# Transformer layer: token mixing, memory attention, product-key experts, layer norms

A Trainium2 kernel in raw Bass, and a series of changes to it. Each change is traced through the code, then its result is given.

Three blocks run in turn: a front block, a block that computes product-key scores, and `peer_block`, where 128 down tiles (the first four multiplied already at the end of the scores block) and 128 up tiles pass through four slots of `raw`, `w_hi` and `w_lo`. SP loads a tile into `raw`, the Scalar engine copies its high part into `w_hi`, GPSIMD subtracts to get `w_lo`, and the Tensor engine forms three products for each part of a tile; `raw_full`, `hi_done`, `split_done` and `tile_done` order these steps. Meanwhile the Vector engine picks the top experts and builds one-hot factors, from which the Tensor engine forms the gate matrices that the Scalar engine copies into `gmat`, for three token blocks. Activations and gates go through the DRAM tensors `act_d` and `gate_d` and come back as `act_u` and `gate_u`, whose product feeds the up tiles. The fourth token block, `GB`, is served by gathered expert rows, and a final layer norm writes `out`.

## The inputs

The reference program's inputs, by name, type and shape:

~~~text
x: float32 [1, 512, 1024]
mem: float32 [1, 256, 1024]
w_in: float32 [1, 1024, 2560]
b_in: float32 [1, 2560]
sgu_g: float32 [1, 4, 128]
sgu_b: float32 [1, 4, 128]
w_spatial: float32 [1, 4, 128, 128]
b_spatial: float32 [1, 4, 128]
conv_w: float32 [1, 3, 1, 512]
w_mix_out: float32 [1, 1024, 1024]
ln1_g: float32 [1, 1024]
ln1_b: float32 [1, 1024]
w_xq: float32 [1, 1024, 1024]
w_xkv: float32 [1, 1024, 2048]
w_xo: float32 [1, 1024, 1024]
ln2_g: float32 [1, 1024]
ln2_b: float32 [1, 1024]
w_pq: float32 [1, 1024, 2048]
sub_keys: float32 [1, 8, 2, 128, 128]
w_down: float32 [1, 16384, 1024]
w_up: float32 [1, 16384, 1024]
ln3_g: float32 [1, 1024]
ln3_b: float32 [1, 1024]
~~~

## The kernel

This version passes the check below. Parts that the changes do not touch are left out, as marked.

~~~python
import concourse.bass as bass
from concourse import mybir
from contextlib import ExitStack
F32 = mybir.dt.float32
F32R = mybir.dt.float32r
BF16 = mybir.dt.bfloat16
F16 = mybir.dt.float16
U32 = mybir.dt.uint32
ALU = mybir.AluOpType
ACT = mybir.ActivationFunctionType
AX = mybir.AxisListType
P = 128
D = 1024
S = 512
M = 256
KC = D // P
TB = S // P
MB = M // P
AH = 4
XH = 4
XD = D // XH
PH = 8
NK = 128
NS = 2 * PH
TOPK = 16
EPS = 1e-5
ALPHA = 2.0 ** 0.25
HALF = D // 2
NEG = -3.0e38
U_K, U_VA, U_CONV, U_UA, U_MIX, U_V, U_XQ, U_XO, FRONT_UNITS = 0, 8, 12, 24, 28, 36, 44, 52, 60
LN1_ORDER = (2, 3, 0, 1)
RING = 4
class Count:
    def __init__(self, sem):
        self.sem, self.n = sem, 0
    def up(self, ins):
        ins.then_inc(self.sem, 1)
        self.n += 1
        return self.n
def held(eng, sem, value, passed):
    eng.wait_ge(sem, value)
    eng.sem_inc(passed, 1)
class Ring:
    def __init__(self, nc, ctx, name, t, units):
        self.nc, self.units, self.raw, self.w_hi, self.w_lo = nc, units, t["raw"], t["w_hi"], t["w_lo"]
        self.raw_full = [ctx.enter_context(nc.semaphore(f"{name}_raw_full{i}")) for i in range(RING)]
        self.hi_done = ctx.enter_context(nc.semaphore(f"{name}_hi_done"))
        self.split_done = ctx.enter_context(nc.semaphore(f"{name}_split_done"))
    def load_first(self, sp, s):
        sp.dma_start(self.raw[:, s, :], self.units[s]).then_inc(self.raw_full[s], 16)
    def high_first(self, act, s):
        act.wait_ge(self.raw_full[s], 16)
        self.nc.scalar.activation(self.w_hi[:, s, :], self.raw[:, s, :], ACT.Copy).then_inc(self.hi_done, 1)
    def low_first(self, pool, s):
        pool.wait_ge(self.hi_done, s + 1)
        self.nc.gpsimd.tensor_tensor(self.w_lo[:, s, :], self.raw[:, s, :], self.w_hi[:, s, :].bitcast(F32),
                                     ALU.subtract).then_inc(self.split_done, 1)
def front_block(nc, t, units, ring, next_ring):
    b_hi, b_lo, ps, ident = t["b_hi"], t["b_lo"], t["ps"], t["ident"]
    ctx = ExitStack()
    with ctx:
        def sb(name, shape, dt=F32):
            return ctx.enter_context(nc.sbuf_tensor(name, shape, dt))
        def sem(name):
            return ctx.enter_context(nc.semaphore(name))
# ... lines 66 to 124 left out
        def _(sp):
            sp.dma_start(kt[:], t["mem_t"]).then_inc(mem_full, 16)
            for u in range(RING):
                sp.dma_start(raw[:, u, :], units[u]).then_inc(raw_full[u], 16)
            sp.dma_start(xt_raw[:], t["x_t"]).then_inc(x_full, 16)
            with sp.Fori(1, FRONT_UNITS // RING) as r:
                for s in range(RING):
                    sp.wait_ge(split_done, RING * r + (s + 1 - RING))
                    sp.dma_start(raw[:, s, :], units[bass.ds(RING * r + s, 1)].rearrange("o p n -> (o p) n")
                                 ).then_inc(raw_full[s], 16)
            sp.wait_ge(x1_ready, TB)
            sp.dma_start(lng[:], t["ln2_g"].partition_broadcast(P)).then_inc(ln2_full, 16)
            sp.dma_start(lnb[:], t["ln2_b"].partition_broadcast(P)).then_inc(ln2_full, 16)
            for s in range(RING):
                sp.wait_ge(split_done, FRONT_UNITS + (s + 1 - RING))
                next_ring.load_first(sp, s)
            sp.wait_ge(x2_ready, TB)
            sp.dma_start(t["x2_d"].rearrange("b p d -> p b d"), xres[:]).then_inc(t["x2_stored"], 16)
        @block.gpsimd
        def _(pool):
            def split_low(r, s):
                u = RING * r + s
                held(pool, hi_done, u + 1, passed_pool)
                nc.gpsimd.tensor_tensor(w_lo[:, s, :], raw[:, s, :], w_hi[:, s, :].bitcast(F32),
                                        ALU.subtract).then_inc(split_done, 1)
            with pool.Fori(0, U_VA // RING) as r:
                for s in range(RING):
                    split_low(r, s)
            pool.wait_ge(par_full, 16 * 8)
            nc.gpsimd.affine_select(out=wst[:], in_=wst[:], pattern=[[0, AH], [1, P]], compare_op=ALU.is_ge,
                                    fill=0.0, base=0, channel_multiplier=-1).then_inc(ws_ready, 1)
            with pool.Fori(U_VA // RING, FRONT_UNITS // RING) as r:
                for s in range(RING):
                    split_low(r, s)
            for s in range(RING):
                pool.wait_ge(unit_done, FRONT_UNITS + (s + 1 - RING))
                next_ring.low_first(pool, s)
        @block.scalar
        def _(act):
            highs = iter(range(FRONT_UNITS))
            def high_parts(until):
                for u in highs:
                    s = u % RING
                    act.wait_ge(raw_full[s], 16 * (u // RING) + 16)
                    if u >= RING:
                        act.wait_ge(unit_done, u - RING + 1)
                    nc.scalar.activation(w_hi[:, s, :], raw[:, s, :], ACT.Copy).then_inc(hi_done, 1)
                    if u + 1 == until:
                        return
# ... lines 174 to 186 left out
            high_parts(U_VA + RING)
            act.dma_start(xres[:], t["x_tok"]).then_inc(xres_full, 16)
            act.dma_start(lng[:], t["ln1_g"].partition_broadcast(P)).then_inc(ln1_full, 16)
            act.dma_start(lnb[:], t["ln1_b"].partition_broadcast(P)).then_inc(ln1_full, 16)
            high_parts(U_VA + 4 + RING)
            for b in range(TB):
                act.wait_ge(va_in, b + 1)
                nc.scalar.activation(tok[:, b, :], tok[:, b, :], ACT.Gelu).then_inc(va_gelu, 1)
            act.wait_ge(var_ready, 1)
            nc.scalar.activation(sd[:], vc[:], ACT.Sqrt).then_inc(sd_ready, 1)
            for j in range(4):
                high_parts(U_CONV + 3 * (j + 1) + RING)
# ... lines 199 to 208 left out
            high_parts(U_MIX + KC + RING + 2)
            act.wait_ge(var_ready, 2)
            nc.scalar.activation(sd[:, 0:TB], vc[:, 0:TB], ACT.Sqrt).then_inc(sd_ready, 1)
            high_parts(U_V + KC + RING)
            for b in range(TB):
# ... lines 214 to 223 left out
            def probs_high(b):
                act.wait_ge(p_tr, b + 1)
                nc.scalar.activation(b_hi[:, :, b * P:(b + 1) * P],
                                     ps[:, 2 * b:2 * b + 2, :].rearrange("p a (c j) -> p (a c) j", j=P),
                                     ACT.Copy).then_inc(p_hi, 1)
# ... lines 229 to 244 left out
            for s in range(RING):
                act.wait_ge(unit_done, FRONT_UNITS + (s + 1 - RING))
                next_ring.high_first(act, s)
            act.wait_ge(var_ready, 3)
            nc.scalar.activation(sd[:, 0:TB], vc[:, 0:TB], ACT.Sqrt).then_inc(sd_ready, 1)
            for b in range(TB):
                act.wait_ge(x2_tr, b + 1)
# ... lines 252 to 255 left out
        def _(pe):
            def mm3(out, l_hi, l_lo, r_hi, r_lo, start, stop):
                nc.tensor.matmul(out, l_hi, r_hi, start=start, stop=False)
                nc.tensor.matmul(out, l_hi, r_lo, start=False, stop=False)
                return nc.tensor.matmul(out, l_lo, r_hi, start=False, stop=stop)
            def by_token(u0, n, banks, x_hi_, x_lo_, order, first=0, part_ready=None, blockwise=False):
                for i in range(n):
                    k = (first + i) % n
                    pe.wait_ge(split_done, u0 + i + 1)
                    if part_ready is not None:
                        pe.wait_ge(part_ready, i + 1)
# ... lines 267 to 275 left out
            def by_channel(u, bank, x_hi_, x_lo_, tokens=S):
                pe.wait_ge(split_done, u + 1)
                s = u % RING
                for k in range(KC):
                    c = slice(k * P, (k + 1) * P)
                    last = mm3(ps[:, bank, 0:tokens], w_hi[:, s, c], w_lo[:, s, c], x_hi_[:, k, :], x_lo_[:, k, :],
                               k == 0, k == KC - 1)
                last.then_inc(unit_done, 1)
# ... lines 284 to 288 left out
            for u in range(4):
                pe.wait_ge(split_done, U_VA + u + 1)
                s = (U_VA + u) % RING
                for i in range(2):
# ... lines 293 to 373 left out
        def _(dve):
            step, added = Count(dve_step), Count(res_added)
            def done():
                dve.wait_ge(dve_step, step.n)
            def inv_std(n, turn):
                done()
                nc.vector.tensor_scalar(vc[:, 0:n], mv[:, 0:n, 1], EPS, None, ALU.add).then_inc(var_ready, 1)
                dve.wait_ge(sd_ready, turn)
                step.up(nc.vector.reciprocal(rc[:, 0:n], sd[:, 0:n]))
                done()
# ... lines 384 to 392 left out
                def statistics(b, ready):
                    dve.wait_ge(res_added, ready)
                    for h in range(2):
                        step.up(nc.vector.bn_stats(bst[:, 2 * b + h, :], xres[:, b, h * HALF:(h + 1) * HALF]))
# ... lines 397 to 419 left out
            def low_part(lo_, hi_, src, sem_):
                nc.vector.tensor_tensor(lo_, src, hi_.bitcast(F32), ALU.subtract).then_inc(sem_, 1)
            dve.wait_ge(mem_hi, 1)
            low_part(mem_t_lo, mem_t_hi, kt[:], mem_split)
# ... lines 424 to 454 left out
            def y_low(n):
                dve.wait_ge(yhi_done, n + 1)
                low_part(b_lo[:, (4 + n) % 8, :], b_hi[:, (4 + n) % 8, :], y_t[:, n % 2, :], y_split)
# ... lines 458 to 511 left out
            def probs_low(b):
                dve.wait_ge(p_hi, b + 1)
                tk = slice(b * P, (b + 1) * P)
                low_part(b_lo[:, :, tk], b_hi[:, :, tk],
                         ps[:, 2 * b:2 * b + 2, :].rearrange("p a (c j) -> p (a c) j", j=P), p_split)
# ... lines 517 to 525 left out
            for b in range(TB):
# ... lines 527 to 529 left out
                for h in range(XH):
                    nc.vector.tensor_scalar(probs[:, b % 2, h, :], probs[:, b % 2, h, :], rs[:, b, h:h + 1], None,
                                            ALU.mult).then_inc(*((p_ready, 1) if h == XH - 1 else (dve_step, 1)))
                    step.n += h < XH - 1
                if b + 2 < TB:
# ... lines 535 to 547 left out
def top_subkeys(nc, k, step, done, s, scores):
# ... lines 549 to 559 left out
    for b in range(TB):
        step(nc.vector.max_index(place[:, s, b, 8:16], best[:, s, b, 8:16], rest[:, b, :]))
def top_experts(nc, step, done, k, b, between):
    top, flat, fi, fif, ab = k["top"], k["flat"], k["fi"], k["fif"], k["ab"]
    c0, c1 = k["c0"], k["c1"]
    vs, isd = (x[:, bass.ds(b, 1)].rearrange("p o (h s) i -> p (o h) s i", s=2) for x in (k["v16"], k["i16"]))
    shape = [P, PH, TOPK, TOPK]
    step(nc.vector.tensor_tensor(c0.rearrange("p h (i j) -> p h i j", i=TOPK),
                                 vs[:, :, 0, :].unsqueeze(3).broadcast_to(shape),
                                 vs[:, :, 1, :].unsqueeze(2).broadcast_to(shape), ALU.add))
    done()
    for h in range(PH):
        step(nc.vector.max(top[:, h, 0:8], c0[:, h, :]))
    done()
    for h in range(PH):
        step(nc.vector.max_index(flat[:, h, 0:8], top[:, h, 0:8], c0[:, h, :]))
        step(nc.vector.match_replace(c1[:, h, :], top[:, h, 0:8], c0[:, h, :], NEG))
    done()
    for h in range(PH):
        step(nc.vector.max(top[:, h, 8:16], c1[:, h, :]))
        if h % 4 == 3:
            between()
    done()
    nc.vector.tensor_tensor(k["ex"][:], top[:], top[:, :, 0:1].broadcast_to([P, PH, TOPK]),
                            ALU.subtract).then_inc(k["exp_in"], 1)
    for h in range(PH):
        step(nc.vector.max_index(flat[:, h, 8:16], top[:, h, 8:16], c1[:, h, :]))
        if h % 4 == 3:
            between()
    done()
    step(nc.vector.tensor_single_scalar(fi[:, 0], flat[:], 4, ALU.logical_shift_right))
    step(nc.vector.tensor_single_scalar(fi[:, 1], flat[:], TOPK - 1, ALU.bitwise_and))
    done()
    step(nc.vector.tensor_copy(fif[:], fi[:]))
    done()
    pk = [x.rearrange("p h (k i) -> p h k i", k=TOPK) for x in (c0, c1)]
    for side in range(2):
        step(nc.vector.tensor_tensor(pk[side], fif[:, side].unsqueeze(3).broadcast_to(shape),
                                     k["iota"][:, 0:TOPK].unsqueeze(1).unsqueeze(1).broadcast_to(shape), ALU.is_equal))
    done()
    for side in range(2):
        step(nc.vector.tensor_tensor(pk[side], pk[side], isd[:, :, side, :].unsqueeze(2).broadcast_to(shape), ALU.mult))
    done()
    for side in range(2):
        step(nc.vector.tensor_reduce(ab[:, side], pk[side], AX.X, ALU.add))
    done()
def gates(nc, step, done, k, out):
    step(nc.vector.tensor_reduce(k["gsum"][:], k["ex"][:], AX.X, ALU.add))
    done()
    step(nc.vector.reciprocal(k["gsum"][:], k["gsum"][:]))
    done()
    step(nc.vector.tensor_tensor(out, k["ex"][:], k["gsum"][:].unsqueeze(2).broadcast_to([P, PH, TOPK]), ALU.mult))
def scores_block(nc, t, units, ring, next_ring):
    b_hi, b_lo, ps = t["b_hi"], t["b_lo"], t["ps"]
    ctx = ExitStack()
    with ctx:
        def sb(name, shape, dt=F32):
            return ctx.enter_context(nc.sbuf_tensor(name, shape, dt))
        def sem(name):
            return ctx.enter_context(nc.semaphore(name))
# ... lines 620 to 634 left out
        def _(sp):
            sp.wait_ge(t["x2_stored"], 16)
            sp.dma_start(skt[:], t["skt"]).then_inc(skt_full, 16)
            with sp.Fori(1, rounds) as r:
                for s in range(RING):
                    sp.wait_ge(split_done, RING * r + (s + 1 - RING))
                    sp.dma_start(raw[:, s, :], units[bass.ds(RING * r + s, 1)].rearrange("o p n -> (o p) n")
                                 ).then_inc(raw_full[s], 16)
            for s in range(RING):
                sp.wait_ge(split_done, NS + (s + 1 - RING))
                next_ring.load_first(sp, s)
            for s in range(RING):
                sp.wait_ge(next_ring.split_done, s + 1)
                sp.dma_start(raw[:, s, :], next_ring.units[RING + s]).then_inc(next_ring.raw_full[s], 16)
        @block.gpsimd
        def _(pool):
            def split_low(r, s):
                u = RING * r + s
                held(pool, hi_done, u + 1, passed_pool)
                nc.gpsimd.tensor_tensor(w_lo[:, s, :], raw[:, s, :], w_hi[:, s, :].bitcast(F32),
                                        ALU.subtract).then_inc(split_done, 1)
            with pool.Fori(1, rounds) as r:
                for s in range(RING):
                    split_low(r, s)
            for s in range(RING):
                pool.wait_ge(unit_done, NS + (s + 1 - RING))
                next_ring.low_first(pool, s)
        @block.tensor
        def _(pe):
            def queries(r, s):
                u = RING * r + s
                pe.wait_ge(split_done, u + 1)
                for k in range(KC):
                    c = slice(k * P, (k + 1) * P)
                    nc.tensor.matmul(ps[:, s, :], w_hi[:, s, c], b_hi[:, k, :], start=k == 0, stop=False)
                    nc.tensor.matmul(ps[:, s, :], w_hi[:, s, c], b_lo[:, k, :], start=False, stop=False)
                    last = nc.tensor.matmul(ps[:, s, :], w_lo[:, s, c], b_hi[:, k, :], start=False, stop=k == KC - 1)
                last.then_inc(unit_done, 1)
            def scores(r, s, first=False):
                u = RING * r + s
                pe.wait_ge(qs_ready, u + 1)
                if not first:
                    pe.wait_ge(sc_ready, u - (RING - 1))
                for b in range(TB):
                    last = nc.tensor.matmul(ps[:, 4 + s, b * P:(b + 1) * P], qs[:, s, b * P:(b + 1) * P],
                                            skt[:, bass.ds(u, 1), :].rearrange("p o n -> p (o n)"),
                                            start=True, stop=True, skip_group_check=True)
                last.then_inc(ss_done, 1)
            queries(0, 0)
            pe.wait_ge(skt_full, 16)
            for s in range(1, RING):
                queries(0, s)
                scores(0, s - 1, first=True)
            queries(1, 0)
            scores(0, RING - 1, first=True)
            for s in range(1, RING):
                queries(1, s)
                scores(1, s - 1)
            with pe.Fori(2, rounds) as r:
                for s in range(RING):
                    queries(r, s)
                    scores(r if s else r - 1, (s - 1) % RING)
            scores(rounds - 1, RING - 1)
            for s in range(RING):
                pe.wait_ge(next_ring.split_done, s + 1)
                pe.wait_ge(qs_ready, NS + (s + 1 - RING))
                down_tile(nc, t, next_ring, s).then_inc(t["down_done"], 1)
        @block.scalar
        def _(act):
            def high_part(r, s):
                u = RING * r + s
                act.wait_ge(raw_full[s], 16 * r + 16)
                act.wait_ge(unit_done, u - (RING - 1))
                nc.scalar.activation(w_hi[:, s, :], raw[:, s, :], ACT.Copy).then_inc(hi_done, 1)
            def queries_out(r, s, first):
                u = RING * r + s
                act.wait_ge(unit_done, u + 1)
                if not first:
                    act.wait_ge(ss_done, u - (RING - 1))
                nc.scalar.activation(qs[:, s, :], ps[:, s, :], ACT.Copy).then_inc(qs_ready, 1)
            for s in range(RING):
                high_part(1, s)
                queries_out(0, s, True)
            with act.Fori(1, rounds - 1) as r:
                for s in range(RING):
                    high_part(r + 1, s)
                    queries_out(r, s, False)
            for s in range(RING):
                queries_out(rounds - 1, s, False)
                next_ring.high_first(act, s)
        @block.vector
        def _(dve):
            steps = Count(dve_step)
            def done():
                dve.wait_ge(dve_step, steps.n)
            with dve.Fori(0, rounds) as r:
                dve.sem_clear(dve_step)
                steps.n = 0
                for s in range(RING):
                    dve.wait_ge(ss_done, RING * r + (s + 1))
                    nc.vector.tensor_copy(sc[:, s], ps[:, 4 + s, :].rearrange("p (b n) -> p b n", b=TB)
                                          ).then_inc(sc_ready, 1)
                    held(dve, sc_ready, RING * r + (s + 1), passed_dve)
                    top_subkeys(nc, k, steps.up, done, s, sc[:, s])
                    done()
                    unit = bass.ds(RING * r + s, 1)
                    steps.up(nc.vector.tensor_copy(t["v16"][:, :, unit, :].rearrange("p b o n -> p b (o n)"),
                                                   k["best"][:, s]))
                    steps.up(nc.vector.tensor_copy(t["i16"][:, :, unit, :].rearrange("p b o n -> p b (o n)"),
                                                   k["place"][:, s]))
                done()
DB = TB - 1
DT = DB * P
GB = TB - 1
HK = PH * TOPK
TILES = NK
RT = 8
RJ = 4
GSCALE = 2.0 ** 15
W4 = RING
ACTS = 4
ROWS = 4
LEAD = 12
BLOCK_TILES = 32
CHOICE_TILES = 16
ROUNDS = P // RT
PIECES = 16
PB = NK // PIECES
XB = 6
def down_tile(nc, t, ring, s):
    out, b_hi, b_lo = t["ps"][:, s, 0:DT], t["b_hi"], t["b_lo"]
    for c in range(KC):
        w = slice(c * P, (c + 1) * P)
        nc.tensor.matmul(out, ring.w_hi[:, s, w], b_hi[:, c, 0:DT], start=c == 0, stop=False)
        nc.tensor.matmul(out, ring.w_hi[:, s, w], b_lo[:, c, 0:DT], start=False, stop=False)
        last = nc.tensor.matmul(out, ring.w_lo[:, s, w], b_hi[:, c, 0:DT], start=False, stop=c == KC - 1)
    return last
def dot_steps():
# ... lines 773 to 781 left out
def peer_block(nc, t, out, ring):
    b_hi, b_lo, ps, ident = t["b_hi"], t["b_lo"], t["ps"], t["ident"]
    ctx = ExitStack()
    with ctx:
        def sb(name, shape, dt=F32):
            return ctx.enter_context(nc.sbuf_tensor(name, shape, dt))
        def sem(name):
            return ctx.enter_context(nc.semaphore(name))
# ... lines 790 to 822 left out
        def h_slot(of, s):
            return of[:, DB * (s % 2):DB * (s % 2) + DB, DT:] if s < 2 else of[:, DB * (s % 2):DB * (s % 2) + DB, 0:P]
# ... lines 825 to 847 left out
        def _(sp):
            def load(u):
                sp.wait_ge(split_done, u - W4 + 1)
                src = t["down_t"][u] if u < TILES else t["up_t"][u - TILES]
                sp.dma_start(raw[:, u % W4, :], src).then_inc(raw_full[u % W4], 16)
            def load_gated(j):
                if j >= W4:
                    sp.wait_ge(h_ready, j - W4 + 1)
                sp.wait_ge(act_stored[j % ACTS], 16 * (j // ACTS) + 16)
                sp.dma_start(act_u[:, j % W4, :], t["act_d"][j]).then_inc(ag_full[j % W4], 16)
                sp.dma_start(gate_u[:, j % W4, :], t["gate_d"][j]).then_inc(ag_full[j % W4], 16)
            sp.dma_start(k["iota"][:], t["iota"].partition_broadcast(P)).then_inc(const_full, 16)
            sp.dma_start(xb_in, t["x2_d"][GB].rearrange("p (c j) -> p c j", c=KC)).then_inc(const_full, 16)
            for u in range(TILES):
                sp.wait_ge(gelu_done, u + 1)
                sp.dma_start(t["act_d"][u], act_t[:, u % ACTS, :]).then_inc(act_stored[u % ACTS], 16)
                load(u + 2 * W4)
                if u == TILES - 5:
                    sp.wait_ge(gate_stored, 16 * PIECES * DB)
                    for j in range(W4):
                        load_gated(j)
            sp.dma_start(xres[:, GB, :], t["x2_d"][GB]).then_inc(xg_full, 16)
            for j in range(W4, 2 * W4):
                load_gated(j)
            for j in range(TILES - 2 * W4):
                load(TILES + j + 2 * W4)
                load_gated(j + 2 * W4)
            sp.dma_start(xres[:, 0:DB, :], t["x2_d"][0:DB].rearrange("b p d -> p b d")).then_inc(x2_full, 16)
            sp.dma_start(lng, t["ln3_g"].partition_broadcast(P)).then_inc(ln_full, 16)
            sp.dma_start(lnb, t["ln3_b"].partition_broadcast(P)).then_inc(ln_full, 16)
            for b in range(TB):
                sp.wait_ge(res_ready, b + 1)
                sp.dma_start(out[0, b * P:(b + 1) * P, :], xres[:, b, :]).then_inc(out_done, 16)
            sp.wait_ge(out_done, 16 * TB)
        @block.gpsimd
        def _(pool):
            def split_low(u):
                s = u % W4
                pool.wait_ge(hi_done, u + 1)
                nc.gpsimd.tensor_tensor(w_lo[:, s, :], raw[:, s, :], w_hi[:, s, :].bitcast(F32),
                                        ALU.subtract).then_inc(split_done, 1)
            def gather(r):
                j, m = r % ROWS, r % HK
                if r >= ROWS:
                    pool.wait_ge(row_free, r - ROWS + 1)
                nc.gpsimd.indirect_dma_start(rows[:, j, :], None, t["w_down"] if r < HK else t["w_up"],
                                             bass.IndirectOffsetOnAxis(ap=expert[:, m:m + 1], axis=0)
                                             ).then_inc(row_full[j], 16)
            for u in range(TILES):
                if u:
                    split_low(u + W4 - 1)
                if u == LEAD:
                    pool.wait_ge(experts_ready, 1)
                for m in range(HK):
                    if min(gathers[m], TILES - 1) == u:
                        gather(m)
            for j in range(TILES):
                if j < TILES - W4 + 1:
                    split_low(TILES + W4 - 1 + j)
                if j == 0:
                    for m in range(ROWS - 1):
                        gather(HK + m)
                if j + ROWS - 1 < HK:
                    gather(HK + ROWS - 1 + j)
        @block.scalar
        def _(act):
            def high_part(u):
                act.wait_ge(raw_full[u % W4], 16 * (u // W4) + 16)
                act.wait_ge(tile_done, u - W4 + 1)
                nc.scalar.activation(w_hi[:, u % W4, :], raw[:, u % W4, :], ACT.Copy).then_inc(hi_done, 1)
            def gelu(u):
                act.wait_ge(tile_done, u + 1)
                if u >= ACTS:
                    act.wait_ge(act_stored[u % ACTS], 16 * (u // ACTS))
                nc.scalar.activation(act_t[:, u % ACTS, :], ps[:, u % W4, 0:DT], ACT.Gelu).then_inc(gelu_done, 1)
            def exponent(i):
                act.wait_ge(exp_in, i)
                nc.scalar.activation(k["ex"][:], k["ex"][:], ACT.Exp).then_inc(exp_out, 1)
            def gate_out(b, rho):
                for i in range(2):
                    act.wait_ge(half_done, halves * b + 2 * rho + i + 1)
                    c = slice(RT * rho + RJ * i, RT * rho + RJ * i + RJ)
                    nc.scalar.activation(gmat[:, :, c].rearrange("p b j -> p j b"),
                                         ps[:, 4 + i, :].rearrange("p (j b) -> p j b", j=RJ),
                                         ACT.Copy).then_inc(half_free, 1)
            def store_piece(b, i):
                if i == 0:
                    act.wait_ge(half_free, halves * (b + 1))
                act.dma_start(t["gate_d"][PB * i:PB * i + PB, :, P * b:P * b + P].rearrange("b a j -> a b j"),
                              gmat[:, PB * i:PB * i + PB, :]).then_inc(gate_stored, 16)
            def h_high(j):
                act.wait_ge(h_ready, j + 1)
                if j >= 2:
                    act.wait_ge(tile_done, TILES + max(0, j - W4 + 1))
                nc.scalar.activation(h_slot(b_hi, j % W4), h_t[:, j % W4, :].rearrange("p (b j) -> p b j", b=DB),
                                     ACT.Copy).then_inc(h_hi_done, 1)
            act.wait_ge(const_full, 32)
            nc.scalar.activation(xb.rearrange("p i (c j) -> p (i c) j", j=P), xb_in, ACT.Copy).then_inc(xb_ready, 1)
            for u in range(TILES):
                gelu(u)
                high_part(u + W4)
                b, i = divmod(u - LEAD, BLOCK_TILES)
                if u == LEAD - 2:
                    exponent(1)
# ... lines 952 to 958 left out
                    store_piece(b - 1, i)
                if b == DB and i < PIECES // 2:
                    store_piece(DB - 1, 2 * i)
                    store_piece(DB - 1, 2 * i + 1)
                if u == TILES - 2:
                    h_high(0)
                    h_high(1)
            act.wait_ge(row_free, HK)
            nc.scalar.activation(coef, dn[:], ACT.Gelu).then_inc(coef_done, 1)
            h_high(2)
            for j in range(TILES):
                if j + 3 < TILES:
                    h_high(j + 3)
                if j + W4 < TILES:
                    high_part(TILES + j + W4)
            act.wait_ge(var_ready, 1)
            nc.scalar.activation(sd[:], vc[:], ACT.Sqrt).then_inc(sd_ready, 1)
        @block.tensor
        def _(pe):
            def turn_picks(b):
                pe.wait_ge(picks_ready, b + 1)
                if b:
                    pe.wait_ge(half_free, halves * b)
                for i, src in enumerate((k["ab"][:, 0], k["ab"][:, 1], gparts[:, 1], gparts[:, 2])):
                    last = nc.tensor.transpose(ps[:, 4, i * P:(i + 1) * P], src.rearrange("p h k -> p (h k)"), ident[:])
                last.then_inc(picks_turned, 1)
            def gate_round(b, rho):
                q = rho % 2
                pe.wait_ge(gb_ready, ROUNDS * b + rho + 1)
                for i in range(2):
                    half = halves * b + 2 * rho + i
                    if half >= 2:
                        pe.wait_ge(half_free, half - 1)
                    for j in range(RJ):
                        o = ps[:, 4 + i, j * P:(j + 1) * P]
                        nc.tensor.matmul(o, eq_a[:, q, i, :, j], gb[:, q, 0, i, :, j], start=True, stop=False,
                                         skip_group_check=True)
                        last = nc.tensor.matmul(o, eq_a[:, q, i, :, j], gb[:, q, 1, i, :, j], start=False, stop=True,
                                                skip_group_check=True)
                    last.then_inc(half_done, 1)
            for u in range(W4, TILES):
                b, i = divmod(u - LEAD, BLOCK_TILES)
                if u >= LEAD and b < DB and i == CHOICE_TILES - 1:
                    turn_picks(b)
                pe.wait_ge(split_done, u + 1)
                pe.wait_ge(gelu_done, u - W4 + 1)
                down_tile(nc, t, ring, u % W4).then_inc(tile_done, 1)
                if u >= LEAD and b < DB and i >= CHOICE_TILES:
                    gate_round(b, i - CHOICE_TILES)
            pe.wait_ge(half_free, halves * DB)
            for j in range(TILES):
                s = (TILES + j) % W4
                pe.wait_ge(split_done, TILES + j + 1)
                pe.wait_ge(h_split, j + 1)
                if j == 0:
                    pe.wait_ge(gelu_done, TILES)
                hh, hl = h_slot(b_hi, j % W4), h_slot(b_lo, j % W4)
                for b in range(DB):
                    for h in range(2):
                        c = slice(h * HALF, (h + 1) * HALF)
                        o = ps[:, 2 * b + h, :]
                        nc.tensor.matmul(o, hh[:, b, :], w_hi[:, s, c], start=j == 0, stop=False)
                        nc.tensor.matmul(o, hh[:, b, :], w_lo[:, s, c], start=False, stop=False)
                        last = nc.tensor.matmul(o, hl[:, b, :], w_hi[:, s, c], start=False, stop=j == TILES - 1)
                    if j == TILES - 1 and b < DB - 1:
                        last.then_inc(block_done, 1)
                last.then_inc(tile_done, 1)
        @block.vector
        def _(dve):
            step_count = Count(dve_step)
            step = step_count.up
            def done():
                dve.wait_ge(dve_step, step_count.n)
            def dot(m):
                j = m % ROWS
                dve.wait_ge(row_full[j], 16 * (m // ROWS) + 16)
                row = rows[:, j, :].rearrange("p (i c) -> p i c", i=2)
                nc.vector.scalar_tensor_tensor(out=row, in0=row, scalar=1.0, in1=xb, op0=ALU.mult, op1=ALU.mult,
                                               accum_out=dn[:, m:m + 1]).then_inc(row_free, 1)
            def dots_until(m):
                while made[0] < m:
                    dot(made[0])
                    made[0] += 1
            made = [0]
            dve.wait_ge(const_full, 32)
            step(nc.vector.tensor_copy(numbers[:], k["iota"][:].unsqueeze(2).broadcast_to([P, P, RJ])))
            top_experts(nc, step, done, k, GB, lambda: None)
            step(nc.vector.scalar_tensor_tensor(out=ef, in0=k["ab"][:, 0].rearrange("p h k -> p (h k)"),
                                                scalar=float(NK), in1=k["ab"][:, 1].rearrange("p h k -> p (h k)"),
                                                op0=ALU.mult, op1=ALU.add))
            done()
            nc.vector.tensor_copy(expert[:], ef).then_inc(experts_ready, 1)
            dve.wait_ge(exp_out, 1)
            gates(nc, step, done, k, gate[:])
            done()
            dve.wait_ge(xb_ready, 1)
            for b in range(DB):
                if b:
                    dve.wait_ge(half_done, halves * b)
                first = made[0]
                top_experts(nc, step, done, k, b, lambda: dots_until(made[0] + 1))
                dve.wait_ge(exp_out, b + 2)
                gates(nc, step, done, k, gparts[:, 0])
                done()
                step(nc.vector.tensor_scalar(gparts[:, 0], gparts[:, 0], GSCALE, None, ALU.mult))
                done()
                step(nc.vector.tensor_copy(gate_h[:], gparts[:, 0]))
                done()
                step(nc.vector.tensor_copy(gparts[:, 1], gate_h[:]))
                done()
                nc.vector.tensor_tensor(gparts[:, 2], gparts[:, 0], gparts[:, 1], ALU.subtract).then_inc(picks_ready, 1)
                dots_until(first + 8)
                dve.wait_ge(picks_turned, b + 1)
                nc.vector.tensor_copy(cols[:], ps[:, 4, :].rearrange("p (i j) -> p i j", i=4)).then_inc(cols_ready, 1)
                dve.wait_ge(cols_ready, b + 1)
                for i in range(ROUNDS):
                    rho = ROUNDS * b + i
                    q = rho % 2
                    if rho >= 2:
                        dve.wait_ge(half_done, 2 * rho - 2)
                    tok = slice(RT * i, RT * i + RT)
                    of = [cols[:, j, tok].rearrange("p (g j) -> p g j", j=RJ).unsqueeze(2).broadcast_to(
                        [P, RT // RJ, P, RJ]) for j in range(4)]
                    many = numbers[:].unsqueeze(1).broadcast_to([P, RT // RJ, P, RJ])
                    nc.vector.tensor_tensor(eq_b[:], many, of[1], ALU.is_equal).then_inc(eq_step, 1)
                    nc.vector.tensor_tensor(eq_a[:, q], many, of[0], ALU.is_equal).then_inc(eq_step, 1)
                    dve.wait_ge(eq_step, 2 * rho + 1)
                    nc.vector.tensor_tensor(gb[:, q, 0], eq_b[:], of[2], ALU.mult).then_inc(gb_step, 1)
                    nc.vector.tensor_tensor(gb[:, q, 1], eq_b[:], of[3], ALU.mult).then_inc(gb_step, 1)
                    dve.wait_ge(eq_step, 2 * rho + 2)
                    dve.wait_ge(gb_step, 2 * rho + 2)
                    dve.sem_inc(gb_ready, 1)
                    dots_until(made[0] + 1)
                dots_until(made[0] + 4)
            dots_until(HK - 4)
            def product(j):
                s = j % W4
                dve.wait_ge(ag_full[s], 32 * (j // W4) + 32)
                nc.vector.scalar_tensor_tensor(out=h_t[:, s, :], in0=act_u[:, s, :], scalar=1.0 / GSCALE,
                                               in1=gate_u[:, s, :], op0=ALU.mult, op1=ALU.mult).then_inc(h_ready, 1)
            def low(j):
                s = j % W4
                dve.wait_ge(h_hi_done, j + 1)
                nc.vector.tensor_tensor(h_slot(b_lo, s), h_t[:, s, :].rearrange("p (b j) -> p b j", b=DB),
                                        h_slot(b_hi, s).bitcast(F32), ALU.subtract).then_inc(h_split, 1)
            def row(j):
                r = HK + j
                dve.wait_ge(row_full[r % ROWS], 16 * (r // ROWS) + 16)
                dve.wait_ge(row_free, r)
                nc.vector.scalar_tensor_tensor(out=acc, in0=rows[:, r % ROWS, :].rearrange("p (i c) -> p i c", i=2),
                                               scalar=coef[:, j:j + 1], in1=acc, op0=ALU.mult, op1=ALU.add
                                               ).then_inc(row_free, 1)
            for j in range(3):
                product(j)
            dots_until(HK)
            low(0)
            low(1)
            dve.wait_ge(xg_full, 16)
            dve.wait_ge(row_free, HK)
            step(nc.vector.tensor_scalar(acc, xres[:, GB, :].rearrange("p (i c) -> p i c", i=2), ALPHA, None, ALU.mult))
            dve.wait_ge(coef_done, 1)
            step(nc.vector.tensor_tensor(coef, coef, gate[:].rearrange("p h k -> p (h k)"), ALU.mult))
            done()
            for j in range(TILES):
                if j + 3 < TILES:
                    product(j + 3)
                if j + 2 < TILES:
                    low(j + 2)
                row(j)
            def statistics(b, of):
                for h in range(2):
                    step(nc.vector.bn_stats(bst[:, 2 * b + h, :], of(h)))
            dve.wait_ge(row_free, 2 * HK)
            statistics(GB, lambda h: ps[:, XB + h, :])
            dve.wait_ge(x2_full, 16)
            for b in range(DB):
                if b < DB - 1:
                    dve.wait_ge(block_done, b + 1)
                else:
                    dve.wait_ge(tile_done, 2 * TILES)
                for h in range(2):
                    c = slice(h * HALF, (h + 1) * HALF)
                    nc.vector.scalar_tensor_tensor(out=xres[:, b, c], in0=xres[:, b, c], scalar=ALPHA,
                                                   in1=ps[:, 2 * b + h, :], op0=ALU.mult, op1=ALU.add
                                                   ).then_inc(res_added, 1)
                if b:
                    dve.wait_ge(res_added, 2 * b)
                    statistics(b - 1, lambda h: xres[:, b - 1, h * HALF:(h + 1) * HALF])
            dve.wait_ge(res_added, 2 * DB)
            statistics(DB - 1, lambda h: xres[:, DB - 1, h * HALF:(h + 1) * HALF])
# ... lines 1149 to 1152 left out
            done()
            nc.vector.tensor_scalar(vc[:], mv[:, :, 1], EPS, None, ALU.add).then_inc(var_ready, 1)
            dve.wait_ge(sd_ready, 1)
            step(nc.vector.reciprocal(rc[:], sd[:]))
            done()
# ... lines 1158 to 1165 left out
            for b in range(TB):
# ... lines 1167 to 1171 left out
                nc.vector.scalar_tensor_tensor(out=xres[:, b, :], in0=xres[:, b, :], scalar=rc[:, b:b + 1],
                                               in1=lnb, op0=ALU.mult, op1=ALU.add).then_inc(res_ready, 1)
def build(nc, ins, out):
    ctx = ExitStack()
    with ctx:
        def sb(name, shape, dt=F32):
            return ctx.enter_context(nc.sbuf_tensor(name, shape, dt))
        t = dict(ins)
        t["x2_d"] = nc.dram_tensor("x2_d", (TB, P, D), F32, kind="Internal").ap()
        t["act_d"] = nc.dram_tensor("act_d", (TILES, P, DT), F32, kind="Internal").ap()
        t["gate_d"] = nc.dram_tensor("gate_d", (TILES, P, DT), F32, kind="Internal").ap()
        t["ident"] = sb("ident", [P, P])
        t["expert"], t["gate"], t["dn"] = sb("expert", [P, HK], U32), sb("gate", [P, PH, TOPK]), sb("dn", [P, HK])
        t["ps"] = ctx.enter_context(nc.psum_tensor("ps", [P, 8, HALF], F32))
        t["raw"], t["w_hi"], t["w_lo"] = (sb("raw", [P, RING, D]), sb("w_hi", [P, RING, D], F32R),
                                          sb("w_lo", [P, RING, D], F32R))
        t["x2_stored"], t["down_done"] = (ctx.enter_context(nc.semaphore(name)) for name in ("x2_stored", "down_done"))
# ... lines 1189 to 1201 left out
    def by_rows(w):
        return w.reshape(-1, P, D)
    def by_columns(w):
        return w.reshape(KC, P, -1, P).transpose(2, 1, 0, 3).reshape(-1, P, D)
# ... lines 1206 to 1231 left out
def kernel(**inputs):
# ... lines 1233 to 1237 left out
    ins = {k[3:]: nc.dram_tensor(k, v.shape, mybir.dt.from_np(v.dtype), kind="ExternalInput").ap()
           for k, v in arrays.items()}
    out = nc.dram_tensor("out", (1, S, D), F32, kind="ExternalOutput").ap()
# ... lines 1241 to 1244 left out
~~~

## The check

Each version is built for the chip and then run in the instruction-level simulator with its race detector on. The run must end, and the outputs must be finite and agree with the reference within bounds. A version can fail by a data race (a PSUM bank conflict among them), a semaphore race, a deadlock, NaN or inf, wrong values, a read of memory that it has not written, or a refusal by the build. The simulator fills memory that was never written with NaN and refuses most reads of bytes that still belong to an earlier tile.

## Change 1, to the kernel above

~~~diff
--- before.py
+++ after.py
@@ -866,7 +866,7 @@
                     sp.wait_ge(gate_stored, 16 * PIECES * DB)
                     for j in range(W4):
                         load_gated(j)
-            sp.dma_start(xres[:, GB, :], t["x2_d"][GB]).then_inc(xg_full, 16)
+                    sp.dma_start(xres[:, GB, :], t["x2_d"][GB]).then_inc(xg_full, 16)
             for j in range(W4, 2 * W4):
                 load_gated(j)
             for j in range(TILES - 2 * W4):
@@ -902,8 +902,6 @@
                     if min(gathers[m], TILES - 1) == u:
                         gather(m)
             for j in range(TILES):
-                if j < TILES - W4 + 1:
-                    split_low(TILES + W4 - 1 + j)
                 if j == 0:
                     for m in range(ROWS - 1):
                         gather(HK + m)
@@ -1108,6 +1106,11 @@
                 nc.vector.scalar_tensor_tensor(out=acc, in0=rows[:, r % ROWS, :].rearrange("p (i c) -> p i c", i=2),
                                                scalar=coef[:, j:j + 1], in1=acc, op0=ALU.mult, op1=ALU.add
                                                ).then_inc(row_free, 1)
+            def split_low(u):
+                s = u % W4
+                dve.wait_ge(hi_done, u + 1)
+                nc.vector.tensor_tensor(w_lo[:, s, :], raw[:, s, :], w_hi[:, s, :].bitcast(F32),
+                                        ALU.subtract).then_inc(split_done, 1)
             for j in range(3):
                 product(j)
             dots_until(HK)
@@ -1124,6 +1127,10 @@
                     product(j + 3)
                 if j + 2 < TILES:
                     low(j + 2)
+                if j == 0:
+                    dve.wait_ge(split_done, TILES + W4 - 1)
+                if j < TILES - W4 + 1:
+                    split_low(TILES + W4 - 1 + j)
                 row(j)
             def statistics(b, of):
                 for h in range(2):
~~~

The load of `xres[:, GB, :]` moves into SP's tile loop, after the first `load_gated` calls, and the subtraction that fills `w_lo` for the up tiles moves from GPSIMD to the Vector engine. Two things are to be checked: whether nothing still uses the bytes of `xres[:, GB, :]` when the load is issued, and whether each `hi_done` that `split_low` awaits can arrive without later Vector work.

The moved load follows `sp.wait_ge(gate_stored, 16 * PIECES * DB)`, which is 768: all 48 `store_piece` DMAs have read `gmat`, behind every `gate_out`. Against the old place it gives up only the order behind `gelu_done` 125 to 128 and `load(132)` to `load(135)`. `xres` lies in `gmat`, and `act_t` is a tensor of its own; what else that work touches (`raw`, `w_hi`, `w_lo`, `ps`, `act_u`, `gate_u`, `h_t`, `rows`, `xb`, `dn` and the `h_slot` parts of `b_hi` and `b_lo`) is still in use at the old place, and the kernel above passes, so `xres` shares none of it. The rest of `b_hi` and `b_lo` is gaps shorter than a block, and chunks 6 and 7 at the end. An `xres` reaching there would also cover slot bytes, if not with block `GB` then with the blocks before it, whose load is not ordered behind the last up tiles. The bytes are free.

`split_low(131 + j)` awaits `hi_done` at 132 + j. For j = 0, `high_part(131)` stands in the Scalar tile loop and needs `tile_done` 128. For j ≥ 1 it follows `h_high(j + 2)`, fed by `product(j + 2)` of trip j - 1. Its `tile_done` 128 + j needs `h_split` j, from `low(j - 1)`, and `split_done` 128 + j, already passed.

GPSIMD's count closes at 4 + 127 = 131, which trip 0 awaits; 125 Vector splits bring 256. `load(135)` awaits 132 from trip 0, whose `xg_full` load now precedes it on SP. No wait needs later Vector work.

Verdict: it passes the check.

Result: the version passed the check.

## Change 2, on top of change 1

~~~diff
--- before.py
+++ after.py
@@ -866,7 +866,7 @@
                     sp.wait_ge(gate_stored, 16 * PIECES * DB)
                     for j in range(W4):
                         load_gated(j)
-                    sp.dma_start(xres[:, GB, :], t["x2_d"][GB]).then_inc(xg_full, 16)
+            sp.dma_start(xres[:, GB, :], t["x2_d"][GB]).then_inc(xg_full, 16)
             for j in range(W4, 2 * W4):
                 load_gated(j)
             for j in range(TILES - 2 * W4):
@@ -902,6 +902,8 @@
                     if min(gathers[m], TILES - 1) == u:
                         gather(m)
             for j in range(TILES):
+                if j < TILES - W4 + 1:
+                    split_low(TILES + W4 - 1 + j)
                 if j == 0:
                     for m in range(ROWS - 1):
                         gather(HK + m)
~~~

The load of `xres[:, GB, :]` returns to its place after SP's tile loop, and GPSIMD's second loop calls `split_low` for the up tiles beside the Vector engine's calls. Two things are to be checked: whether SP reaches the load that raises `xg_full` without needing Vector work behind that wait, and whether `split_done` rises exactly once for each tile written to `w_lo`.

SP's last trip runs `load(135)`, which awaits `split_done` at 132. GPSIMD's first loop leaves 131, and its `split_low(131)` adds one once `high_part(131)` in the Scalar tile loop raises `hi_done` to 132. The gathers before it await at most `row_free` 124, and those dots precede `dve.wait_ge(xg_full, 16)`. SP reaches the `xg_full` load.

Past `xg_full`, Vector trip 0 calls `split_low(131)` again, and `split_done` can become 133 with tile 132 unsplit. SP, past `load_gated(7)`, has `load(136)` awaiting exactly 133, and it targets `raw[:, 0, :]`, where tile 132 lies. The Scalar `high_part(132)` awaits only tile 132's own load and `tile_done` 129. Its read of `raw` is unordered against `load(136)`: a data race.

A second fault is the Vector split itself, which reads slot 3 after `load(135)`. By the Trainium skill's "DMA: Bandwidth & Descriptors", a semaphore write lands after earlier writes of its engine, so `xg_full` orders that load first. This gives wrong values, visible only in the outputs, so the race is met first.

Verdict: it fails with a data race.

Result: the version failed with a data race.

~~~text
RaceCondition: Single-core race (core 0)
READ(raw) without proper synchronization with prior op WRITE(raw) that updates down_raw_full0 to 560, but this READ only waited on down_raw_full0 >= 544. The prior op is SDMA packets on HWDGE queue of SP (qSPDynamicHW) engines 0,1,2,3,4,5,6,7,8,9,10,11,12,13,14,15 (#365 on engine 0).
Prior Instruction I-4073 :  SP DMACopy wait:S[down_split_done]>=133 out=[dt.float32@raw_set:[[4096, 128], [1, 1024]]] in=[dt.float32@in_up_t_set+1048576:[[1024, 128], [1, 1024]]] queue=qSPDynamicHW mode=Copy oob_is_err=True cce_op=AluOpType.bypass single_packet=False ant_dge_precooked=True  update:S[down_raw_full0]+=16
[cut]
~~~

## Change 3, to the kernel above

~~~diff
--- before.py
+++ after.py
@@ -971,8 +971,10 @@
                     h_high(j + 3)
                 if j + W4 < TILES:
                     high_part(TILES + j + W4)
-            act.wait_ge(var_ready, 1)
-            nc.scalar.activation(sd[:], vc[:], ACT.Sqrt).then_inc(sd_ready, 1)
+            for i in range(TB):
+                act.wait_ge(var_ready, i + 1)
+                b = GB if i == 0 else i - 1
+                nc.scalar.activation(sd[:, b:b + 1], vc[:, b:b + 1], ACT.Sqrt).then_inc(sd_ready, 1)
         @block.tensor
         def _(pe):
             def turn_picks(b):
~~~

The Scalar engine's final square root over all of `vc` becomes `TB` one-column square roots, each behind its own `var_ready` value and each raising `sd_ready`. Two things are to be checked: whether the Vector engine raises `var_ready` to every value awaited before it needs the results, and whether its wait on `sd_ready` covers every column of `sd` that the reciprocal reads.

The Vector engine writes all four columns with `nc.vector.tensor_scalar(vc[:], mv[:, :, 1], EPS, None, ALU.add)`, and this one instruction raises `var_ready` by 1. The Scalar loop awaits `i + 1`, so the values are 1, 2, 3 and 4. Trip 0 passes at 1; trip 1 awaits 2, for which the Vector sequence up to the reciprocal has no second increment.

Trip 0 takes `b = GB`, which is 3, so it writes only `sd[:, 3:4]` and raises `sd_ready` to 1. The Vector engine's next wait is still `dve.wait_ge(sd_ready, 1)`, met by that one column. It then issues `nc.vector.reciprocal(rc[:], sd[:])`, which reads columns 0 to 3. Columns 0, 1 and 2 have not been written by any square root at that moment.

So the reciprocal reads unwritten bytes of `sd`; on a chip three token blocks would be scaled by stale memory. The Scalar engine parked on `var_ready` at 2 is a second fault, a stall. The read comes first, because a stall shows only when nothing else can run.

Verdict: it reads memory that it has not written, or goes out of bounds.

Result: the version read memory that it had not written, or went out of bounds.

~~~text
RuntimeError: Attempt to read data for sbuf tensor sd3 (id: 72) accessed memory that's potentially conflicting with
  - zc (line 63, 
~~~

## Change 4, to the kernel above

~~~diff
--- before.py
+++ after.py
@@ -875,8 +875,9 @@
             sp.dma_start(xres[:, 0:DB, :], t["x2_d"][0:DB].rearrange("b p d -> p b d")).then_inc(x2_full, 16)
             sp.dma_start(lng, t["ln3_g"].partition_broadcast(P)).then_inc(ln_full, 16)
             sp.dma_start(lnb, t["ln3_b"].partition_broadcast(P)).then_inc(ln_full, 16)
-            for b in range(TB):
-                sp.wait_ge(res_ready, b + 1)
+            for i in range(TB):
+                b = GB if i == 0 else i - 1
+                sp.wait_ge(res_ready, i + 1)
                 sp.dma_start(out[0, b * P:(b + 1) * P, :], xres[:, b, :]).then_inc(out_done, 16)
             sp.wait_ge(out_done, 16 * TB)
         @block.gpsimd
~~~

SP's final loop stores block `GB` first and then the other blocks, still waiting for `res_ready` to rise by one before each store. Two things are to be checked: whether `res_ready` at `i + 1` guarantees that the chosen `xres[:, b, :]` is finished in the Vector engine's order, and whether every block is stored once so that `out_done` reaches `16 * TB`.

The Vector engine's last loop is `for b in range(TB)`, and its final instruction for a block writes `xres[:, b, :]` and carries `.then_inc(res_ready, 1)`. The blocks therefore finish in the order 0, 1, 2, 3, and `res_ready` at 1 stands for block 0 alone. SP's first trip has i = 0 and `b = GB`, which is 3, and waits for `res_ready` at 1. It then issues a DMA that reads `xres[:, 3, :]`.

Block 3 is finished only when `res_ready` reaches 4. After the first increment the Vector engine goes on through blocks 1 and 2 and then writes `xres[:, 3, :]`. No Vector wait in that loop's printed instruction covers `out_done`, and SP's wait of 1 does not cover block 3, so the store's read and that write are unordered: a data race. A chip could send an unnormalized block to `out`.

The later trips wait for 2, 3 and 4 and store blocks 0, 1 and 2, each already finished. Every block is stored once, so `out_done` would reach 64; the count is sound while the data of block 3 is not.

Verdict: it fails with a data race.

Result: the version failed with a data race.

~~~text
RaceCondition: Single-core race (core 0)
WRITE(gmat) without proper synchronization with prior op READ(gmat) that updates out_done to 16, but this WRITE only waited on out_done >= 0. The prior op is SDMA packets on HWDGE queue of SP (qSPDynamicHW) engines 0,1,2,3,4,5,6,7,8,9,10,11,12,13,14,15 (#728 on engine 0).
Prior Instruction I-4796 :  SP DMACopy wait:S[res_ready]>=1 out=[dt.float32@out_set+393216:[[1024, 128], [1, 1024]]] in=[dt.float32@gmat_set+8192:[[16384, 128], [1, 1024]]] queue=qSPDynamicHW mode=Copy oob_is_err=True cce_op=AluOpType.bypass single_packet=False ant_dge_precooked=True  update:S[out_done]+=16
[cut]
~~~

## Change 5, to the kernel above

~~~diff
--- before.py
+++ after.py
@@ -1040,7 +1040,7 @@
                     dot(made[0])
                     made[0] += 1
             made = [0]
-            dve.wait_ge(const_full, 32)
+            dve.wait_ge(const_full, 16)
             step(nc.vector.tensor_copy(numbers[:], k["iota"][:].unsqueeze(2).broadcast_to([P, P, RJ])))
             top_experts(nc, step, done, k, GB, lambda: None)
             step(nc.vector.scalar_tensor_tensor(out=ef, in0=k["ab"][:, 0].rearrange("p h k -> p (h k)"),
@@ -1056,7 +1056,7 @@
                 if b:
                     dve.wait_ge(half_done, halves * b)
                 first = made[0]
-                top_experts(nc, step, done, k, b, lambda: dots_until(made[0] + 1))
+                top_experts(nc, step, done, k, b, lambda: dots_until(made[0] + 2))
                 dve.wait_ge(exp_out, b + 2)
                 gates(nc, step, done, k, gparts[:, 0])
                 done()
~~~

The Vector engine's first wait on `const_full` drops from 32 to 16, and the callback passed to `top_experts` makes two dots per call instead of one. Two things are to be checked: whether `const_full` at 16 guarantees that all of `k["iota"]` has landed, and whether GPSIMD can issue the gather behind each earlier dot's `row_full` without awaiting Vector work that follows that dot.

SP issues two DMAs that raise `const_full`: the broadcast into `k["iota"]` and the load into `xb_in`, each with `.then_inc(const_full, 16)`. The Trainium skill's "DMA: Bandwidth & Descriptors" says that a DMA's engines post their increments independently, and that with two DMAs in flight on one semaphore the later one's increments can fill the earlier one's count. Issue order on SP does not make the first DMA complete first.

A value of 16 can thus come from the `xb_in` load, or from a mix, while part of `k["iota"]` is missing. The Vector engine passes its wait at 16 and at once reads `k["iota"]` in the copy into `numbers`. Only 32 stands for both transfers. This is a semaphore race, and a chip could build `numbers` from stale bytes.

`top_experts` calls `between` at `h` 3 and 7 of two loops, four times, so eight dots replace four and `dots_until(first + 8)` then adds none. Each `gather(m)` from m = 4 on awaits `row_free` at m - 3, raised by an earlier dot. The wait on `const_full` precedes all of them, so it decides.

Verdict: it fails with a semaphore race.

Result: the version failed with a semaphore race.

~~~text
SemaphoreRace: DVE (I-14828) waits for semaphore $185 const_full >= 16, which can be met by SP (I-3528) (incremented it to 16) and also by SP (I-3529) (incremented it to 32): on hardware the wait may pass after either.
~~~

## Change 6, to the kernel above

~~~diff
--- before.py
+++ after.py
@@ -866,7 +866,7 @@
                     sp.wait_ge(gate_stored, 16 * PIECES * DB)
                     for j in range(W4):
                         load_gated(j)
-            sp.dma_start(xres[:, GB, :], t["x2_d"][GB]).then_inc(xg_full, 16)
+                    sp.dma_start(xres[:, GB, :], t["x2_d"][GB]).then_inc(xg_full, 16)
             for j in range(W4, 2 * W4):
                 load_gated(j)
             for j in range(TILES - 2 * W4):
~~~

The load of `xres[:, GB, :]` moves from after SP's tile loop into the branch at `u == TILES - 5`, behind the first `load_gated` calls. Two things are to be checked: whether no engine or DMA still uses the bytes behind `xres[:, GB, :]` at that point, and whether `xg_full` still reaches 16 only when the data that `acc` is built from has landed.

The branch at `u == TILES - 5` begins with `sp.wait_ge(gate_stored, 16 * PIECES * DB)`, 16 × 16 × 3 = 768. All 48 gate stores have read `gmat`, and `store_piece` had awaited `half_free`, so the `gate_out` writes are over too. The move drops only the order behind `gelu_done` 125 to 128 and `load(132)` to `load(135)`. The buffers of that work stay busy past the old place: stores of `act_t` are in flight, up tiles use `raw`, `w_hi`, `w_lo`, `ps` and the `h_slot` parts of `b_hi` and `b_lo`, the last dots use `xb` and `dn`, and `act_u`, `gate_u`, `h_t` and `rows` still turn over. `xres` lies in `gmat`, and `act_t` is a tensor of its own; the kernel above passes, so `xres` shares none of the others either. The rest of `b_hi` and `b_lo` is gaps shorter than a block, and chunks 6 and 7 at the end; an `xres` reaching there would also cover slot bytes, if not with block `GB` then with the blocks before it, whose load is not ordered behind the last up tiles. So its bytes are idle here.

The load keeps its source `t["x2_d"][GB]` and its single `.then_inc(xg_full, 16)`, and the Vector engine still awaits 16 before `tensor_scalar` reads `xres[:, GB, :]` into `acc`. The later load covers `xres[:, 0:DB, :]`, other blocks, and the final loop writes block `GB` behind `row_free` at 256, after that read on the same queue. SP gains no wait by the move, so `xg_full` means landed data and no circle appears.

Verdict: it passes the check.

Result: the version passed the check.

## Change 7, to the kernel above

~~~diff
--- before.py
+++ after.py
@@ -866,13 +866,14 @@
                     sp.wait_ge(gate_stored, 16 * PIECES * DB)
                     for j in range(W4):
                         load_gated(j)
-            sp.dma_start(xres[:, GB, :], t["x2_d"][GB]).then_inc(xg_full, 16)
             for j in range(W4, 2 * W4):
                 load_gated(j)
-            for j in range(TILES - 2 * W4):
-                load(TILES + j + 2 * W4)
-                load_gated(j + 2 * W4)
+            sp.dma_start(xres[:, GB, :], t["x2_d"][GB]).then_inc(xg_full, 16)
             sp.dma_start(xres[:, 0:DB, :], t["x2_d"][0:DB].rearrange("b p d -> p b d")).then_inc(x2_full, 16)
+            for j in range(TILES):
+                if j + 2 * W4 < TILES:
+                    load(TILES + j + 2 * W4)
+                    load_gated(j + 2 * W4)
             sp.dma_start(lng, t["ln3_g"].partition_broadcast(P)).then_inc(ln_full, 16)
             sp.dma_start(lnb, t["ln3_b"].partition_broadcast(P)).then_inc(ln_full, 16)
             for b in range(TB):
~~~

SP now loads `xres[:, GB, :]` after the second group of `load_gated` calls and `xres[:, 0:DB, :]` before the remaining tile loads, whose loop gains a bounds test. Two things are to be checked: whether the bytes of `xres[:, 0:DB, :]` are out of use when that load is issued, and whether the `h_ready` values awaited before the `GB` load arrive without the Vector engine passing `xg_full`.

The load of `xres[:, 0:DB, :]` now stands directly behind the `GB` load on SP's queue, after the 768 of `gate_stored`. Its reader, the residual sum, awaits `x2_full` far behind. Whether its bytes are idle is not put to the test, because SP stops before this line.

Ahead of the `GB` load come `load_gated(4)` to `load_gated(7)`, and each begins with `sp.wait_ge(h_ready, j - W4 + 1)`, so the values are 1, 2, 3 and 4. The Vector engine raises `h_ready` once per `product`. It makes `product(0)`, `product(1)` and `product(2)` before `dve.wait_ge(xg_full, 16)`; `product(3)` is the first call of the loop behind that wait.

So `h_ready` stops at 3. SP parks in `load_gated(7)` on 4 and never issues the load that raises `xg_full`. The Vector engine parks on `xg_full` at 16 and never reaches `product(3)`. Only `low(0)` and `low(1)` have run, so `h_split` stays at 2 and the Tensor engine parks on 3 at its third up tile. The circle is closed: a deadlock.

Verdict: it deadlocks.

Result: the version deadlocked.

~~~text
DeadlockException: Deadlock detected!
simulate(): machine quiescent with 41 timeline(s) still parked — deadlock:
  core 0 I-12307: parked on DeviceAcquire { device: Engine { engine: PE, component: WAIT_STAGE }, role: OTHER, parts: DeviceParts { mask: 65535, mode: 0 } }
  core 0 I-12307: parked on SemWait { wait: SyncWait { sync_type: semaphore, id: 208, ant_name: Some("h_split"), wait_mode: sem_ge_imm, wait_value: Some(3), wait_reg: None }, receive_overhead_ns: 29 }
  core 0 I-12308: parked on DeviceAcquire { device: Engine { engine: PE, component: WAIT_STAGE }, role: OTHER, parts: DeviceParts { mask: 65535, mode: 0 } }
  core 0 I-12309: parked on DeviceAcquire { device: Engine { engine: PE, component: WAIT_STAGE }, role: OTHER, parts: DeviceParts { mask: 65535, mode: 0 } }
[cut]
~~~
